# A change to a kernel

A Trainium2 kernel in raw Bass. Each change is traced through the code before it is run; then its result is given, and at the end why.

## The inputs

From the reference program:

~~~python
D_MODEL = 1024
BATCH = 1
SEQ = 256
DEPTH = 1
MIX_WIDTH = D_MODEL
MOBA_HEAD_DIM = 64
MOBA_WIDTH = MIX_WIDTH // 2
MOBA_HEADS = MOBA_WIDTH // MOBA_HEAD_DIM
MOBA_BLOCK = 256
MOBA_TOPK = 3
MOBA_Q_CHUNK = 64
GDN_HEAD_DIM = 128
GDN_WIDTH = MIX_WIDTH - MOBA_WIDTH
GDN_HEADS = GDN_WIDTH // GDN_HEAD_DIM
GDN_CONV = 4
GDN_CHUNK = 64
N_GROUPS = 4
EXPERTS_PER_GROUP = 8
EXPERT_TOPK = 2
EXPERT_FF = D_MODEL // 4
RMS_EPS = 1e-6
IN_SPLITS = (MOBA_WIDTH, MOBA_WIDTH, MOBA_WIDTH, 3 * GDN_WIDTH, GDN_WIDTH, GDN_HEADS, GDN_HEADS)
IN_PROJ_WIDTH = 3 * MOBA_WIDTH + 4 * GDN_WIDTH + 2 * GDN_HEADS
GRID_W = 64
CTX_LEN = 256
HEAD_DIM = 64
A_HEADS = 8
A_KV_HEADS = 2
A_WINDOW = 128
A_BLOCK = 128
B_HEADS = 8
NA_MAX_KH = 8
NA_KW = 16
NA_ROW_BLOCK = 2
A_WIDTH = A_HEADS * HEAD_DIM
A_KV_WIDTH = A_KV_HEADS * HEAD_DIM
B_WIDTH = B_HEADS * HEAD_DIM
MIX_WIDTH_2 = A_WIDTH + B_WIDTH
IN_COLS = A_WIDTH + 2 * A_KV_WIDTH + 3 * B_WIDTH
N_MOD = 6
ROPE_BASE = 10000.0
EPS = 1e-6
def setup_inputs(seed=0):
    out = dict(first_inputs(seed))
    for name, value in second_inputs(seed + 1).items():
        if name != "x":
            out[name + "_2"] = value
    return out
def setup_inputs(seed=0):
    import zlib
    import numpy as np
    out = dict(_drawn_inputs(seed))
    spreads = {}
    factors = {'gdn_norm': 3.549,
     'final_norm': 2.919,
     'b_mod_2': 3.455,
     'norm1_g_2': 6.725,
     'qn_a_2': 8.0,
     'kn_a_2': 8.0,
     'sink_a_2': 8.0,
     'qn_b_2': 8.0,
     'kn_b_2': 8.0,
     'rpb_b_2': 25.646,
     'on_a_2': 13.955,
     'on_b_2': 19.901,
     'norm2_g_2': 3.933}
    for name, (base, spread) in spreads.items():
        noise = np.random.default_rng([zlib.crc32(name.encode()), seed]).standard_normal(out[name].shape)
        drawn = base * np.exp(spread * noise) if base else spread * noise
        out[name] = __import__('jax').numpy.asarray(drawn.astype(out[name].dtype))
    for name, factor in factors.items():
        out[name] = (out[name] * factor).astype(out[name].dtype)
    return out
~~~

## The kernel

This version passes the check below. Parts that the changes do not touch are left out, as marked.

~~~python
from contextlib import ExitStack
import concourse.bass as bass
import numpy as np
from concourse import mybir
F32 = mybir.dt.float32
F32R = mybir.dt.float32r
I32 = mybir.dt.int32
ALU = mybir.AluOpType
ACT = mybir.ActivationFunctionType
AX = mybir.AxisListType.X
P = 128
T = 256
NB = T // P
D = 1024
KD = D // P
EPS = 1e-6
# ... lines 17 to 19 left out
GH, GD = 4, 128
# ... lines 21 to 23 left out
NG, EG, NE, FF = 4, 8, 32, 256
NR = NG + NE
SLOTS = 32
EPG = P // SLOTS
ROUNDS = T // SLOTS
# ... lines 29 to 35 left out
SLOT = 2048
# ... lines 37 to 40 left out
MOD_LEVELS, MOD_DELTA, MOD_MIXED = (0, 1, 2, 3, 4, 5, 6), (7, 8, 9), (10, 11)
def constants():
    cols, at = [], {}
# ... lines 44 to 46 left out
        at[name] = (sum(c.shape[1] for c in cols), a.shape[1])
# ... lines 48 to 64 left out
    put("sumrow", np.tile((i % 32 == 0)[:, None], (1, P)).astype(np.float64))
# ... lines 66 to 82 left out
    put("tie", np.tile(np.concatenate([np.arange(NG, 0, -1), np.arange(EG, 0, -1)])[None], (P, 1)))
    put("epsq", np.full((P, 1), GD * EPS))
    put("epsk", np.full((P, 1), EPS))
    return np.ascontiguousarray(np.concatenate(cols, 1).astype(np.float32)), at
# ... lines 87 to 93 stand in the diff
def two_blocks(nc, consts, where, i, out):
    with ExitStack() as ctx:
        def sb(name, shape, dt=F32):
            return ctx.enter_context(nc.sbuf_tensor(name, shape, dt))
        def sem(name):
            return ctx.enter_context(nc.semaphore(name))
        C = sb("consts", [P, consts.shape[1]])
        def c(name):
            a, n = where[name]
            return C[:, a:a + n]
        ring = sb("ring", [P, NS, SLOT])
        xres = sb("residual", [P, NB, D])
        parts, end = {}, 0
        with ExitStack() as place:
            for name, first, shape in (("hidden_parts", 2048, [P, 2, 2, 512]), ("unit_parts0", 8192, [P, 2, SLOT]),
                                       ("unit_parts1", 13824, [P, 2, SLOT]), ("column_parts", 17920, [P, 2, KD, T]),
                                       ("unit_parts2", 22016, [P, 2, SLOT])):
                if first > end:
                    place.enter_context(nc.sbuf_tensor(f"before_{name}", [P, first - end], F32))
# ... lines 113 to 116 left out
        arena = sb("arena", [P, 28836])
        vc = sb("vec_cols", [P, N_ROWS])
        modT = sb("mod_cols", [P, 48, 2])
        modA = sb("mod_gains", [P, 3, KD])
        wr = sb("w_route", [P, KD, NR])
# ... lines 122 to 126 left out
        col = sb("small", [P, 512])
        def ar(a, *dims):
            n = int(np.prod(dims))
            v = arena[:, a:a + n]
            if len(dims) == 1:
                return v
            names = "abcd"[:len(dims)]
            return v.rearrange(f"p ({' '.join(names)}) -> p {' '.join(names)}", **dict(zip(names[1:], dims[1:])))
# ... lines 135 to 143 left out
        BT = ar(16420, NB, 512)
        kdec, S1, R = ar(17444, GH, P), ar(17956, GH, P), ar(18468, GH, P)
        o = ar(18980, NB, GH, P)
        mS, mE, mP = ar(20004, 2, 384), ar(20772, 2, 384), ar(21540, 2, 384)
        mixT = ar(22308, 8, T)
        mp = ar(24356, 2, 512)
        csil = ar(25380, KD, 32)
        rows = ar(25636, P)
# ... lines 152 to 158 stand in the diff
        Ysb = ar(14848, 2, 512)
        posall, comball = ar(15872, NB, ROUNDS * NE), ar(16384, NB, ROUNDS * NE)
        ffn_bc, fin_bc = ar(16896, D), ar(17920, D)
        rt = ar(18944, 1024)
        sqc = ar(14372, NB, D)
        hnc, hTc = ar(20004, NB, D), ar(22180, KD, T)
        cA = ar(24228, NB, 256)
        cB = ar(24740, NB, 1024)
        hTx = ar(0, KD, T)
        E2, PT2 = ar(20004, 4, 512), ar(22052, 4, 512)
# ... lines 169 to 174 stand in the diff
        qaT, kaT, qbT, kbT = ar(15360, 4, T), ar(16384, 1, T), ar(16640, 4, T), ar(17664, 4, T)
        kcaT, kcbT = ar(18688, 1, T), ar(18944, 4, T)
# ... lines 177 to 181 left out
        PSV = [ctx.enter_context(nc.psum_tensor(f"psv{n}", [P, 512], F32)) for n in range(3)]
        PSA = [ctx.enter_context(nc.psum_tensor(f"psa{n}", [P, 512], F32)) for n in range(3)]
# ... lines 184 to 189 stand in the diff
        s_pad0, s_pad1, s_pad2, s_bias_rows, bias_done = map(sem, ("s_pad0", "s_pad1", "s_pad2", "s_bias_rows", "bias_done"))
        v_ready, v_free, a_ready, a_free = map(sem, ("v_ready", "v_free", "a_ready", "a_free"))
        mod_ready, mod_copied = sem("mod_ready"), sem("mod_copied")
        power_req, power_done, dve_chain, act_chain = map(sem, ("power_req", "power_done", "dve_chain", "act_chain"))
        moe_unit_used, moe_onehots_picked = sem("moe_unit_used"), sem("moe_onehots_picked")
        unit_landed = [sem(f"unit_landed{n}") for n in range(NS)]
        expert_landed = [sem(f"expert_landed{n}") for n in range(MU)]
        unit2_landed = [sem(f"unit2_landed{n}") for n in range(NS)]
        squares_done, rows_normed, pad_done, silu_done, conv_done, qk_squares_done, qk_normed = map(
            sem, ("squares_done", "rows_normed", "pad_done", "silu_done", "conv_done", "qk_squares_done", "qk_normed"))
        log_decay_done, decay_rows_done, decay_exp_done, decay_arg_done, decay_done, csil_ready, csil_done, softplus_req, softplus_done = map(
# ... lines 201 to 203 left out
        moba_max_done, moba_exp_done, moba_probs_done, delta_out_done, first_block_done, attention_added = map(
# ... lines 205 to 207 left out
        moe_onehots_done, moe_tokens_ready, moe_tokens_copied, moe_scatter_ready, moe_scatter_copied, moe_gate_up_done, moe_silu_done, moe_hidden_done, moe_hidden_turned, moe_hidden_copied, moe_down_done, moe_down_copied, moe_sums_ready, moe_sums_added = map(
            sem, ("moe_onehots_done", "moe_tokens_ready", "moe_tokens_copied", "moe_scatter_ready", "moe_scatter_copied", "moe_gate_up_done", "moe_silu_done", "moe_hidden_done", "moe_hidden_turned", "moe_hidden_copied", "moe_down_done",
                  "moe_down_copied", "moe_sums_ready", "moe_sums_added"))
        scores2_done, exps2_done, turned2_done, probs2_copied, heads_squared = map(sem, ("scores2_done", "exps2_done", "turned2_done", "probs2_copied", "heads_squared"))
        upper_done, lower_done, columns_split = map(sem, ("upper_done", "lower_done", "columns_split"))
        qk2_normed, max2_done, sink_req, sink_exp_done, values2_done, values2_copied, heads_divided = map(
            sem, ("qk2_normed", "max2_done", "sink_req", "sink_exp_done", "values2_done", "values2_copied", "heads_divided"))
        mlp_gate_summed, mlp_up_summed = sem("mlp_gate_summed"), sem("mlp_up_summed")
        mlp_bank_ready, mlp_down_done, mlp_gate_done, mlp_hidden_done, mlp_sum_done, result_done, dbg = map(
# ... lines 217 to 222 stand in the diff
        Gc = col[:, 40:48].rearrange("p (b n) -> p b n", b=NB)
        gam = col[:, 48:56].rearrange("p (b n) -> p b n", b=NB)
        bgam = col[:, 56:60]
        nbeta = col[:, 60:68].rearrange("p (b n) -> p b n", b=NB)
# ... lines 227 to 245 left out
        def unit512(lst, w, c0, ncols=512):
            kk = SLOT // ncols
# ... lines 248 to 265 left out
        unit512(pre, w_in2, 1280)
        NPRE = len(pre)
        mslot = [(NPRE + n) % NS if n < NS else n for n in range(MU)]
        def mod_bank(n):
            return PSX[1 if n < MOD_MIXED[0] else n % 2]
        out_banks = (PSA[0], PSA[1], PSA[2], PSX[0])
        def mview(n):
            return ring[:, mslot[n], :] if n < NS else xslot[:, n - NS, :]
        w_gate = i["w_gate"].rearrange("l g e d f -> (l g e) d f")
        w_up = i["w_up"].rearrange("l g e d f -> (l g e) d f")
        w_down = i["w_down"].rearrange("l g e f d -> (l g e) f d")
        def load_expert_unit(sp, n, e0):
            v = mview(n).rearrange("p (e n) -> p e n", e=EPG)
            if n < KD:
                up_half, pair = divmod(n, 4)
                src = (w_gate, w_up)[up_half][bass.ds(e0, EPG), :, :].rearrange("e (p k) f -> p e (k f)", k=KD)
                sp.dma_start(v, src[:, :, pair * 2 * FF:(pair + 1) * 2 * FF]).then_inc(expert_landed[n], 32)
            else:
                half, fc = divmod(n - KD, 2)
                src = w_down[bass.ds(e0, EPG), fc * P:(fc + 1) * P, half * 512:half * 512 + 512]
# ... lines 286 to 309 left out
        SB, TB = (PSA[0], PSA[1], PSA[2], PSV[2]), (PSV[0], PSV[1])
# ... lines 311 to 323 left out
        at = {}
        freed, freed2 = [], []
        @block.tensor
        def _(pe):
# ... lines 328 to 332 left out
            def v_bank():
                nonlocal nv
                nv += 1
                if nv > 3:
                    pe.wait_ge(v_free, nv - 3)
                return PSV[(nv - 1) % 3]
            def a_bank():
                nonlocal na
                na += 1
                if na > 3:
                    pe.wait_ge(a_free, na - 3)
                return PSA[(na - 1) % 3]
            def unit(k=1):
                nonlocal nu
                got = []
                for _ in range(k):
                    pe.wait_ge(unit_landed[nu % NS], 16 * (nu // NS + 1))
                    ncols, src = pre[nu]
                    got.append(slot_view(nu, ncols, src))
# ... lines 352 to 370 stand in the diff
            pe.wait_ge(a_free, na)
            def cols_T(units):
                for pair in range(2):
                    bank = a_bank()
# ... lines 375 to 391 left out
            def mod_products(n):
                if n == 0:
                    pe.wait_ge(csil_done, 1)
                units = unit(2)
                bank = mod_bank(n)
                before = [m for m in range(n) if mod_bank(m) is bank]
                if before:
                    pe.wait_ge(mod_copied, before[-1] + 1)
                for r in range(2):
                    for j in range(4):
                        k = 4 * r + j
                        mm = pe.matmul(bank[32 * j:32 * j + 32, :], csil[:, k, :], units[r][:, j, :],
                                       start=(r == 0), stop=(r == 1))
                mm.then_inc(mod_ready, 1)
                freed.extend([(mod_ready, n + 1)] * 2)
            def mod_sums(n):
                pe.wait_ge(mod_copied, n + 1)
                bank = v_bank()
                for cc in range(4):
                    mm = pe.matmul(bank[:, 2 * cc:2 * cc + 2], mp[:, n % 2, cc * P:(cc + 1) * P], c("sum2"),
                                   start=True, stop=True)
                mm.then_inc(v_ready, 1)
                if n in (4, 5, 10, 11):
                    bank = v_bank()
                    pe.matmul(bank[:], c("sumrow"), mp[:, n % 2, :], start=True, stop=True).then_inc(v_ready, 1)
                at["mod", n] = nv
            def mod_tiles(tiles):
                for m, n in enumerate(tiles):
                    mod_products(n)
                    if m > 0:
                        mod_sums(n - 1)
                mod_sums(tiles[-1])
            for n in range(3):
                cols_T(unit(2))
                if n == 0:
                    pe.wait_ge(s_rows, 16 * len(ROWS))
# ... lines 428 to 606 left out
            for hp in range(2):
                bank = v_bank()
                for hh in range(2):
                    for b in range(NB):
                        mm = pe.transpose(bank[:, hh * T + b * P:hh * T + b * P + P], o[:, b, 2 * hp + hh, :], ident)
                mm.then_inc(v_ready, 1)
            project(out_units[1], 2, 0, 4)
            pe.wait_ge(v_free, nv)
# ... lines 615 to 621 stand in the diff
                for b in blocks:
                    bank = a_bank()
                    for k in range(KD):
                        per = KD // len(units)
                        mm = pe.matmul(bank[:, 0:ncols], hTc[:, k, b * P:(b + 1) * P], units[k // per][:, k % per, :],
                                       start=(k == 0), stop=(k == KD - 1))
                    mm.then_inc(a_ready, 1)
                    at["ctx", n, b] = na
# ... lines 630 to 655 stand in the diff
            pe.matmul(bank[:, 0:NE], c("before"), sel[:, 0, :], start=True, stop=True)
            pe.matmul(bank[:, NE:2 * NE], c("ones"), sel[:, 0, :], start=True, stop=False)
# ... lines 658 to 664 stand in the diff
            trips = value_trips(pe)
            mXT, mCT, mG, mHT, mY, mSc = PSA[0:2], PSV[0], PSV[1], PSV[2], (PSA[2], PSX[0]), (PSX[1], PSV[0])
# ... lines 667 to 721 left out
            def unit2(n):
                pe.wait_ge(unit2_landed[n % NS], 16 * (n // NS + 1))
                ncols, src = post[n]
# ... lines 725 to 930 left out
        def _(sp):
# ... lines 932 to 934 left out
            def stream(first, end):
                for n in range(first, end):
                    ncols, src = pre[n]
                    if n >= NS:
                        sp.wait_ge(*freed[n - NS])
                    sp.dma_start(slot_view(n, ncols, src), src).then_inc(unit_landed[n % NS], 16)
            for name, src in (("attn", v("attn_norm").rearrange("l (c p) -> (l c) p", p=P)),
# ... lines 942 to 944 left out
                              ("on_b", v("on_b_2").rearrange("l (c p) -> (l c) p", p=P)),
# ... lines 946 to 952 stand in the diff
                    stream(0, 2)
            sp.dma_start(brow[:], v("b_mod_2").rearrange("l (n c) -> (l n) c", c=P)).then_inc(s_rows, 16)
            stream(2, 4)
            sp.dma_start(C[:, FIRST:], i["consts"][:, FIRST:]).then_inc(s_const, 16)
            sp.dma_start(head4[:, 0, :], v("A_log").broadcast_to((P, 4))).then_inc(s_small, 16)
            sp.dma_start(head4[:, 1, :], v("dt_bias").broadcast_to((P, 4))).then_inc(s_small, 16)
            for n, name in enumerate(("qn_a_2", "kn_a_2", "qn_b_2", "kn_b_2")):
                sp.dma_start(qkn[:, n, :], v(name).broadcast_to((P, HD))).then_inc(s_small, 16)
            sp.dma_start(sink[:], v("sink_a_2").broadcast_to((P, AH))).then_inc(s_small, 16)
# ... lines 962 to 969 stand in the diff
                    sp.wait_ge(*freed[NPRE - NS + n])
                elif n == NS:
                    sp.wait_ge(out_sum_added, 2 * NB)
                load_expert_unit(sp, n, 0)
            sp.wait_ge(trips_ready, 1)
            trips = value_trips(sp)
            def expert_slot_free(n, t):
                if n == KD - 1:
                    sp.wait_ge(moe_gate_up_done, t + 1)
# ... lines 979 to 1005 left out
        def _(act):
            na = 0
            nch = 0
            def link(ins):
                nonlocal nch
                nch += 1
                ins.then_inc(act_chain, 1)
                act.wait_ge(act_chain, nch)
            def a_take():
                nonlocal na
                na += 1
                act.wait_ge(a_ready, na)
                return PSA[(na - 1) % 3]
            v = lambda name: i[name]
            act.dma_start(C[:, 0:FIRST], i["consts"][:, 0:FIRST]).then_inc(s_ident, 16)
# ... lines 1021 to 1028 stand in the diff
                        b_ = bank[:, kk * T:(kk + 1) * T]
                        if scale is None:
                            ins = act.activation(dst[:, k, :], b_, ACT.Copy)
                        elif shift is None:
                            ins = act.activation(dst[:, k, :], b_, ACT.Copy, scale=scale[:, k:k + 1])
                        else:
                            ins = act.activation(dst[:, k, :], b_, ACT.Identity, scale=scale[:, k:k + 1],
                                                 bias=shift[:, k:k + 1])
                    ins.then_inc(a_free, 1)
# ... lines 1038 to 1070 left out
            for n in range(4):
                bank = a_take()
                act.activation(sq[:, 2 * n:2 * n + 2, :], bank[:].rearrange("p (c t) -> p c t", c=2), ACT.Sqrt,
                               scale=(float(GD) if n < 2 else 1.0),
# ... lines 1075 to 1082 left out
            moba_inputs(1)
            def x_mod(n):
                act.wait_ge(mod_ready, n + 1)
                if n >= 2:
                    act.wait_ge(v_ready, at["mod", n - 2])
                act.activation(mp[:, n % 2, :], mod_bank(n)[:], ACT.Copy).then_inc(mod_copied, 1)
            act.wait_ge(log_decay_done, 2)
            act.activation(gam[:], Gc[:], ACT.Exp).then_inc(decay_exp_done, 1)
            act.wait_ge(decay_arg_done, 1)
            act.activation(kd[:], kd_arg[:], ACT.Exp).then_inc(decay_exp_done, 1)
            act.activation(DU[:], DU[:], ACT.Exp).then_inc(decay_done, 1)
            moba_inputs(2)
            moba_inputs(3)
            for b in range(NB):
                bank = a_take()
                act.activation(z[:, b, :], bank[:], ACT.Silu).then_inc(a_free, 1)
# ... lines 1099 to 1104 left out
            def moba_exp(h):
# ... lines 1106 to 1108 left out
                for b in range(NB):
                    s0, n = b * P, (b + 1) * P
                    ins = act.activation(mE[:, h % 2, s0:s0 + n], mS[:, h % 2, s0:s0 + n], ACT.Exp,
                                         bias=mmax[:, 2 * (h % 2) + b:2 * (h % 2) + b + 1],
                                         accum_out=msum[:, 2 * (h % 2) + b:2 * (h % 2) + b + 1])
# ... lines 1114 to 1126 left out
            act.wait_ge(v_ready, at["E", MH - 1])
            act.dma_start(hnc[:], v("ctx_2").rearrange("a (b p) d -> p (a b) d", p=P)).then_inc(s_ctx, 16)
            for n in MOD_DELTA:
                x_mod(n)
            act.wait_ge(s_ctx, 16)
            act.wait_ge(v_ready, at["Y"])
# ... lines 1133 to 1157 stand in the diff
            mXT, mCT, mG, mY = PSA[0:2], PSV[0], PSV[1], (PSA[2], PSX[0])
            for ahead in (moe_tokens_copied, moe_down_copied):
                act.sem_inc(ahead, 1)
            with act.Fori(0, trips) as t:
                act.wait_ge(moe_gate_up_done, t + 1)
                for half in range(2):
                    act.wait_ge(moe_tokens_ready, 2 * t + 1 + half)
                    act.activation(XT[:, 4 * half:4 * half + 4, :], mXT[half][:].rearrange("p (k s) -> p k s", k=4),
                                   ACT.Copy).then_inc(moe_tokens_copied, 1)
                act.wait_ge(moe_scatter_ready, t + 2)
                act.wait_ge(moe_sums_ready, 4 * t + 1)
                act.activation(CT[:], mCT[:, 0:NB * P], ACT.Copy).then_inc(moe_scatter_copied, 1)
                act.wait_ge(moe_gate_up_done, t + 2)
                act.wait_ge(moe_hidden_done, t + 1)
                act.activation(sg[:], mG[:, 0:FF], ACT.Silu).then_inc(moe_silu_done, 1)
                for half in range(2):
# ... lines 1174 to 1190 stand in the diff
                act.activation(pA[:, b, 0:512].rearrange("p (c v d) -> p v c d", c=4, v=2),
                               bank[:].rearrange("p (v c d) -> p v c d", c=4, v=2), ACT.Copy).then_inc(a_free, 1)
            a_out([pB[:, b, c0:c0 + 512] for c0 in (512, 0, 1024) for b in range(NB)])
# ... lines 1194 to 1213 left out
            for n in range(NT + 2):
                if n < NT:
# ... lines 1216 to 1218 left out
                    act.activation(E2[:, n % 4, :], SB[n % 4][:], ACT.Exp, bias=nm2[:, stat(n):stat(n) + 1],
                                   accum_out=rs2[:, stat(n):stat(n) + 1]).then_inc(exps2_done, 1)
# ... lines 1221 to 1260 left out
        def _(dve):
            nv = nch = nrs = nsq = 0
            vec = nc.vector
            def link(ins):
                nonlocal nch
                nch += 1
                ins.then_inc(dve_chain, 1)
                dve.wait_ge(dve_chain, nch)
            def v_take():
                nonlocal nv
                nv += 1
                dve.wait_ge(v_ready, nv)
                return PSV[(nv - 1) % 3]
            def rsqrt(src, dst, n, scale=None):
                nonlocal nrs
                vec.tensor_scalar(dst, src, 1.0 / n, EPS, ALU.mult, ALU.add).then_inc(power_req, 1)
                nrs += 1
                dve.wait_ge(power_done, nrs)
                if scale is not None:
                    link(vec.tensor_scalar(dst, dst, scale, None, ALU.mult))
            def turned(dst, scale=None, shift=None):
                for kp in (0, 2):
                    bank = v_take()
                    for kk in range(2):
                        k = 2 * kp + kk
                        b_ = bank[:, kk * T:(kk + 1) * T]
                        if scale is None:
                            ins = vec.tensor_copy(dst[:, k, :], b_)
                        elif shift is None:
                            ins = vec.tensor_scalar(dst[:, k, :], b_, scale[:, k:k + 1], None, ALU.mult)
                        else:
                            ins = vec.tensor_scalar(dst[:, k, :], b_, scale[:, k:k + 1], shift[:, k:k + 1],
# ... lines 1293 to 1315 stand in the diff
                return v.unsqueeze(2).broadcast_to((P, v.shape[1], n))
            bank = v_take()
            vec.tensor_copy(vc[:, 0:KD], bank[:, 0:KD]).then_inc(v_free, 1)
# ... lines 1319 to 1345 left out
            dtb = head4[:, 1, :].unsqueeze(1).broadcast_to((P, NB, 4))
            link(vec.tensor_tensor(gt[:, 0], gab[:, :, 0:4], dtb, ALU.add))
# ... lines 1348 to 1353 stand in the diff
                link(vec.reciprocal(sq[:, 4 * n:4 * n + 4, :], sq[:, 4 * n:4 * n + 4, :]))
                vec.tensor_tensor(g[:, 4 * n:4 * n + 4, :], g[:, 4 * n:4 * n + 4, :], sq[:, 4 * n:4 * n + 4, :],
# ... lines 1356 to 1376 left out
            def mod_cols(n):
                bank = v_take()
                vec.tensor_tensor(modT[:, 4 * n:4 * n + 4, :], bank[:, 0:8].rearrange("p (k r) -> p k r", k=4),
                                  bcol[:, 4 * n:4 * n + 4].unsqueeze(2).broadcast_to((P, 4, 2)),
                                  ALU.add).then_inc(v_free, 1)
                if n in (4, 5, 10, 11):
                    which, half = n // 10, n % 2
                    bank = v_take()
                    dve.wait_ge(s_gate, 32)
                    gv = gbc[:, which, half * 512:half * 512 + 512]
                    vec.tensor_tensor(gv, gv, bank[:], ALU.add).then_inc(v_free, 1)
# ... lines 1388 to 1492 left out
            dve.wait_ge(squares_done, nsq)
# ... lines 1494 to 1496 left out
            ins.then_inc(rows_normed, 1)
            for m in range(2 * NB):
                half, b = divmod(m, 2)
# ... lines 1500 to 1512 stand in the diff
                    return v_
# ... lines 1514 to 1517 left out
            sel, lg, gp, ing = f(0, NB, NG, EG), f(64, NB, NR), f(136, NB, NG), f(144, NB, EG)
# ... lines 1519 to 1522 left out
            dn, wi, s8, comb = f(346, NB), f(348, NB, EG), f(364, NB, EG), f(380, NB, NG, EG)
# ... lines 1524 to 1532 stand in the diff
            link(vec.tensor_tensor(gw[:], gw[:], tie_g, ALU.mult))
            link(vec.tensor_reduce(gmw, gw[:], AX, ALU.max))
            link(vec.tensor_tensor(goh[:], gw[:], over(gmw, NG), ALU.is_equal))
# ... lines 1536 to 1561 left out
            vec.tensor_tensor(sel[:], g4, s8.unsqueeze(2).broadcast_to((P, NB, NG, EG)), ALU.mult).then_inc(chosen_done, 1)
            dve.wait_ge(chosen_done, 1)
            bank = v_take()
            self_ = sel.rearrange("p b g e -> p b (g e)")
            link(vec.scalar_tensor_tensor(pos[:], bank[:, 0:2 * NE].rearrange("p (b e) -> p b e", b=NB), 1.0, self_,
# ... lines 1567 to 1579 stand in the diff
            for ahead in (moe_hidden_done, moe_hidden_copied, moe_sums_added):
                dve.sem_inc(ahead, 1)
            with dve.Fori(0, trips) as t:
# ... lines 1583 to 1593 left out
                for half in range(2):
                    for b in range(NB):
# ... lines 1596 to 1598 left out
                        xv = xres[:, b, half * 512:half * 512 + 512]
# ... lines 1600 to 1609 stand in the diff
                vec.tensor_tensor(tabs[:, 2 * n], c("cos").rearrange("p (b d) -> p b d", b=NB),
                                  gain.unsqueeze(1).broadcast_to((P, NB, HD)), ALU.mult)
# ... lines 1612 to 1699 left out
            for n in range(NT + 4):
                if n < NT:
# ... lines 1702 to 1704 left out
                    src = SB[n % 4][:]
# ... lines 1706 to 1803 left out
        def _(pool):
            nrs = 0
            pl = nc.gpsimd
            def power(dst):
                nonlocal nrs
                nrs += 1
                pool.wait_ge(power_req, nrs)
                pl.tensor_tensor(dst, dst, c("neghalf")[:, 0:dst.shape[1]], ALU.pow).then_inc(power_done, 1)
# ... lines 1812 to 1824 stand in the diff
            for dst in (X, Y):
                pl.tensor_copy(dst.rearrange("p b h j -> p (b h) j"), start).then_inc(inverse_started, 1)
            for n in range(LEVELS):
                if n == 0:
                    pool.wait_ge(v_free, at["BT"])
                if n >= 2:
                    pool.wait_ge(v_ready, at["W", n - 2])
                mask = c(f"level{n}").unsqueeze(1).broadcast_to((P, NB * GH, P))
                pl.tensor_tensor(BTm[:, n % 2].rearrange("p b (h j) -> p (b h) j", h=GH),
                                 BT.rearrange("p b (h j) -> p (b h) j", h=GH), mask, ALU.mult).then_inc(level_masked, 1)
# ... lines 1835 to 1842 stand in the diff
                pl.tensor_tensor(bias[b], bias[b], mask, ALU.add).then_inc(bias_done, 1)
            for nh in (2, 2, 8, 8, 8, 8):
                power(rsn[:, 0:2 * nh])
# ... lines 1846 to 1867 left out
~~~

## The check

Each version is built for the chip and then run in the instruction-level simulator with its race detector on. The run must end, and the outputs must be finite and agree with the reference within bounds. A version can fail by a data race, a semaphore race, a deadlock, NaN or inf, wrong values, a read of memory that it has not written, or a refusal by the build. The simulator fills memory that was never written with NaN and refuses most reads of bytes that still belong to an earlier tile.

## Change 1, to the kernel above

~~~diff
--- before.py
+++ after.py
@@ -87,7 +87,7 @@
 ROWS = {}
 _n = 0
 for _name, _k in (("attn", 8), ("norm1", 8), ("norm2", 8), ("on_a", 4), ("on_b", 4), ("conv", TAPS * GQKV),
-                  ("gdn", 1), ("c", 8), ("c_ctx", 8)):
+                  ("gdn", 1), ("c", 8), ("c_ctx", 8), ("ffn", 8)):
     ROWS[_name] = _n
     _n += _k
 N_ROWS = _n
@@ -152,7 +152,7 @@
         padr = ar(25764, 1024)
         gbc = ar(26788, 2, D)
         xslot = ar(0, 4, SLOT)
-        h2, h2T = ar(8192, NB, D), ar(10240, KD, T)
+        h2, xT = ar(8192, NB, D), ar(10240, KD, T)
         XT = ar(12288, KD, P)
         sg, hid, hidT, CT = ar(13312, FF), ar(13568, FF), ar(13824, FF), ar(14080, NB * P)
         Pd, PdC = ar(14336, NB, EPG, SLOTS), ar(14592, NB, EPG, SLOTS)
@@ -169,6 +169,7 @@
         sqo = ar(14336, 2, 512)
         oT, h3T = ar(2048, KD, T), ar(0, KD, T)
         hnx = ar(4096, NB, D)
+        xgain, sqg = ar(8192, NB, D), ar(10240, NB, D)
         onat = ar(4096, NB, D)
         pA = ar(8192, NB, 768)
         pB = ar(9728, NB, 1536)
@@ -184,6 +185,7 @@
         PSX = [ctx.enter_context(nc.psum_tensor(f"psx{n}", [P, 512], F32)) for n in range(2)]
         rpb_pad = nc.dram_tensor("rpb_pad", (BH, 1024), F32, kind="Internal").ap()
         out_sum_ready, out_sum_added = sem("out_sum_ready"), sem("out_sum_added")
+        gained, route_gained, logits_ready, logits_taken = map(sem, ("gained", "route_gained", "logits_ready", "logits_taken"))
         s_ident, s_const, s_gain, s_gate, s_rows, s_small, s_wr = map(sem, ("s_ident", "s_const", "s_gain", "s_gate", "s_rows", "s_small", "s_wr"))
         s_x = [sem(f"s_x{b}") for b in range(NB)]
         s_ctx, s_fin_bc, s_ffn_bc, s_out = map(sem, ("s_ctx", "s_fin_bc", "s_ffn_bc", "s_out"))
@@ -217,6 +219,7 @@
             sem, ("mlp_bank_ready", "mlp_down_done", "mlp_gate_done", "mlp_hidden_done", "mlp_sum_done", "result_done", "dbg"))
         ss = col[:, 0:2]
         rstd = col[:, 4:6]
+        both_ss, both_rstd = col[:, 0:4], col[:, 4:8]
         gab = col[:, 8:24].rearrange("p (b n) -> p b n", b=NB)
         beta = col[:, 24:32].rearrange("p (b n) -> p b n", b=NB)
         gl = col[:, 32:40].rearrange("p (b n) -> p b n", b=NB)
@@ -352,19 +355,28 @@
                     nu += 1
                 return got
             ident = c("ident")
+            def turn_pair(src, kp, bank):
+                for kk in range(2):
+                    for b in range(NB):
+                        k = 2 * kp + kk
+                        mm = pe.transpose(bank[:, kk * T + b * P:kk * T + b * P + P], src[:, b, k * P:(k + 1) * P], ident)
+                return mm
             def turn(src):
                 for kp in range(KD // 2):
-                    bank = v_bank() if kp % 2 == 0 else a_bank()
-                    for kk in range(2):
-                        for b in range(NB):
-                            k = 2 * kp + kk
-                            mm = pe.transpose(bank[:, kk * T + b * P:kk * T + b * P + P],
-                                              src[:, b, k * P:(k + 1) * P], ident)
-                    mm.then_inc(v_ready if kp % 2 == 0 else a_ready, 1)
+                    if kp % 2 == 0:
+                        turn_pair(src, kp, v_bank()).then_inc(v_ready, 1)
+                    else:
+                        turn_pair(src, kp, a_bank()).then_inc(a_ready, 1)
+            def keep_busy(n):
+                for _ in range(n):
+                    pe.matmul(PSX[1][0:32, 0:KD * 32], csil[:, 0, :], csil.rearrange("p k c -> p (k c)"), start=True, stop=True)
+            pe.wait_ge(csil_ready, 1)
+            keep_busy(7)
             pe.wait_ge(s_ident, 16)
             pe.wait_ge(s_gain, 16)
             bank = v_bank()
             pe.transpose(bank[:, 0:KD], rows[0:KD, :], ident[0:KD, 0:KD]).then_inc(v_ready, 1)
+            keep_busy(6)
             pe.wait_ge(rows_normed, 1)
             turn(hn)
             pe.wait_ge(v_free, nv)
@@ -615,7 +627,26 @@
             project(out_units[0], 0, 4, KD)
             project(out_units[0], 1, 4, KD)
             project(out_units[1], 2, 4, KD)
+            route_banks = (PSX[1], PSA[(na + 2) % 3])
+            at["route"] = route_banks
+            def route(k0, k1):
+                for b in range(NB):
+                    for k in range(k0, k1):
+                        mm = pe.matmul(route_banks[b][:, 0:NR], xT[:, k, b * P:(b + 1) * P], wr[:, k, :],
+                                       start=(k == 0), stop=(k == KD - 1))
+                    if k1 == KD:
+                        mm.then_inc(logits_ready, 1)
+            pe.wait_ge(out_sum_added, NB)
+            for kp in range(2):
+                turn_pair(xres, kp, v_bank()).then_inc(v_ready, 1)
             project(out_units[1], 3, 0, KD)
+            pe.wait_ge(v_free, nv)
+            pe.wait_ge(out_sum_added, NB + 1)
+            pe.wait_ge(route_gained, 1)
+            route(0, 4)
+            pe.wait_ge(out_sum_added, 2 * NB)
+            for kp in range(2, 4):
+                turn_pair(xres, kp, v_bank()).then_inc(v_ready, 1)
             for half in range(2):
                 freed.extend([(out_sum_ready, 2 * half + 2)] * 2)
             def ctx_cols(n, units, ncols, blocks=range(NB)):
@@ -630,26 +661,18 @@
                 if b == NB - 1:
                     freed.extend([(a_ready, na)] * len(units))
             pe.wait_ge(rows_normed, 2)
-            pe.wait_ge(out_sum_added, 2 * NB)
-            turn(hnc)
-            hc_at = nv
-            mod_tiles(MOD_MIXED)
-            pe.wait_ge(v_free, hc_at)
+            turn_pair(hnc, 0, a_bank()).then_inc(a_ready, 1)
+            turn_pair(hnc, 1, a_bank()).then_inc(a_ready, 1)
+            pe.wait_ge(v_free, nv)
+            route(4, KD)
+            pe.wait_ge(logits_taken, NB)
+            turn_pair(hnc, 2, a_bank()).then_inc(a_ready, 1)
+            turn_pair(hnc, 3, a_bank()).then_inc(a_ready, 1)
+            mod_products(MOD_MIXED[0])
+            mod_products(MOD_MIXED[1])
             pe.wait_ge(a_free, na)
-            ctx_cols(0, unit(1), 256)
-            pe.wait_ge(rows_normed, 3)
-            turn(h2)
-            pe.wait_ge(v_free, nv)
-            pe.wait_ge(a_free, na)
-            pe.wait_ge(s_wr, 32)
-            bank = v_bank()
-            for b in range(NB):
-                for k in range(KD):
-                    mm = pe.matmul(bank[:, b * NR:(b + 1) * NR], h2T[:, k, b * P:(b + 1) * P], wr[:, k, :],
-                                   start=(k == 0), stop=(k == KD - 1))
-            mm.then_inc(v_ready, 1)
-            kb_units = unit(2)
-            ctx_cols(1, kb_units, 512, (0,))
+            ka_units = unit(1)
+            ctx_cols(0, ka_units, 256, (0,))
             sel = rt[:, 0:NB * NE].rearrange("p (b e) -> p b e", b=NB)
             pe.wait_ge(chosen_done, 1)
             bank = v_bank()
@@ -658,7 +681,11 @@
             pe.matmul(bank[:, NE:2 * NE], c("before"), sel[:, 1, :], start=False, stop=True)
             pe.matmul(bank[:, 2 * NE:3 * NE], c("ones"), sel[:, 0, :], start=True, stop=False)
             pe.matmul(bank[:, 2 * NE:3 * NE], c("ones"), sel[:, 1, :], start=False, stop=True).then_inc(v_ready, 1)
-            ctx_cols(1, kb_units, 512, (1,))
+            ctx_cols(0, ka_units, 256, (1,))
+            mod_sums(MOD_MIXED[0])
+            mod_sums(MOD_MIXED[1])
+            ctx_cols(1, unit(2), 512)
+            pe.wait_ge(rows_normed, 3)
             pe.wait_ge(v_free, nv)
             pe.wait_ge(a_free, na)
             pe.wait_ge(trips_ready, 1)
@@ -946,7 +973,8 @@
                               ("conv", v("conv_w").rearrange("l i (c p) -> (l i c) p", p=P)),
                               ("gdn", v("gdn_norm")),
                               ("c", v("c_2").rearrange("l (c p) -> (l c) p", p=P)),
-                              ("c_ctx", v("c_ctx_2").rearrange("(c p) -> c p", p=P))):
+                              ("c_ctx", v("c_ctx_2").rearrange("(c p) -> c p", p=P)),
+                              ("ffn", v("ffn_norm").rearrange("l (c p) -> (l c) p", p=P))):
                 r0 = ROWS[name]
                 sp.dma_start(rows[r0:r0 + src.shape[0], :], src).then_inc(s_gain if name == "attn" else s_rows, 16)
                 if name == "attn":
@@ -962,8 +990,8 @@
             for which in range(2):
                 c0 = (2 + 3 * which) * D
                 sp.dma_start(gbc[:, which, :], v("b_mod_2")[:, c0:c0 + D].broadcast_to((P, D))).then_inc(s_gate, 16)
-            sp.dma_start(wr[:, :, 0:NG], v("w_group").rearrange("l (p k) g -> p (l k) g", k=KD)).then_inc(s_wr, 16)
-            sp.dma_start(wr[:, :, NG:NR], v("w_router").rearrange("l (p k) g -> p (l k) g", k=KD)).then_inc(s_wr, 16)
+            sp.dma_start(wr[:, :, 0:NG], v("w_group").rearrange("l (k p) g -> p (l k) g", p=P)).then_inc(s_wr, 16)
+            sp.dma_start(wr[:, :, NG:NR], v("w_router").rearrange("l (k p) g -> p (l k) g", p=P)).then_inc(s_wr, 16)
             stream(4, NPRE)
             for n in (*range(NS - 2), *range(NS, MU), NS - 2, NS - 1):
                 if n < NS:
@@ -1021,8 +1049,8 @@
             def squares(src, dst):
                 for b in range(NB):
                     act.activation(dst[:, b, :], src[:, b, :], ACT.Square, accum_out=ss[:, b:b + 1]).then_inc(squares_done, 1)
-            def turned(dst, scale=None, shift=None):
-                for kp in (1, 3):
+            def turned(dst, scale=None, shift=None, pairs=(1, 3)):
+                for kp in pairs:
                     bank = a_take()
                     for kk in range(2):
                         k = 2 * kp + kk
@@ -1133,25 +1161,23 @@
             for b in range(NB):
                 act.activation(sqc[:, b, :], hnc[:, b, :], ACT.Square, accum_out=ss5[:, b:b + 1]).then_inc(squares_done, 1)
             act.wait_ge(out_sum_added, 2 * NB)
+            squares(xres, h2)
             act.dma_start(ffn_bc, v("ffn_norm").broadcast_to((P, D))).then_inc(s_ffn_bc, 16)
             act.dma_start(fin_bc, v("final_norm").unsqueeze(0).broadcast_to((P, D))).then_inc(s_fin_bc, 16)
-            squares(xres, h2)
-            turned(hTc, modA[:, 1, :], modT[:, 0:KD, 1])
-            for n in MOD_MIXED:
-                x_mod(n)
-            act.wait_ge(s_pad2, 16)
+            turned(hTc, modA[:, 1, :], modT[:, 0:KD, 1], pairs=range(KD // 2))
             def a_out(dsts):
                 for dst in dsts:
                     bank = a_take()
                     act.activation(dst, bank[:, 0:dst.shape[1]], ACT.Copy).then_inc(a_free, 1)
-            a_out([cA[:, b, :] for b in range(NB)])
-            turned(h2T)
             act.wait_ge(route_exp_req, 1)
             lg = rt[:, 64:136].rearrange("p (b n) -> p b n", b=NB)
             gp = rt[:, 136:144].rearrange("p (b n) -> p b n", b=NB)
             ing = rt[:, 144:160].rearrange("p (b n) -> p b n", b=NB)
             act.activation(gp[:], gp[:], ACT.Exp)
             act.activation(ing[:], ing[:], ACT.Exp).then_inc(route_exp_done, 1)
+            for n in MOD_MIXED:
+                x_mod(n)
+            a_out([cA[:, b, :] for b in range(NB)])
             a_out([cB[:, b, 0:512] for b in range(NB)])
             act.wait_ge(trips_ready, 1)
             trips = value_trips(act)
@@ -1174,17 +1200,20 @@
                     act.wait_ge(moe_down_done, 2 * t + 1 + half)
                     act.activation(Ysb[:, half, :], mY[half][:], ACT.Copy).then_inc(moe_down_copied, 1)
             act.wait_ge(moe_sums_added, 4 * trips + 1)
+            squares(xres, hnx)
+            for b in range(NB):
+                act.wait_ge(gained, b + 1)
+                act.activation(sqg[:, b, :], xgain[:, b, :], ACT.Square,
+                               accum_out=both_ss[:, 2 + b:3 + b]).then_inc(squares_done, 1)
             act.wait_ge(s_pad2, 16)
             for b in range(NB):
                 for r2 in range(2):
                     src = bass.AP(tensor=rpb_pad.tensor, offset=(7 - 2 * b - r2) * GRID,
                                   ap=[[1, GRID], [1024, BH], [1, T]])
                     act.dma_start(bias[b][GRID * r2:GRID * r2 + GRID], src).then_inc(s_bias_rows, 16)
-            squares(xres, hnx)
-            act.wait_ge(first_block_done, NB)
-            squares(xres, hnx)
             a_out([cB[:, b, 512:1024] for b in range(NB)])
             turned(hTx, modA[:, 0, :], modT[:, 0:KD, 0])
+            act.wait_ge(first_block_done, NB)
             a_out([pA[:, b, 512:768] for b in range(NB)])
             for b in range(NB):
                 bank = a_take()
@@ -1293,23 +1322,15 @@
                                                     ALU.mult, ALU.add)
                     ins.then_inc(v_free, 1)
             def every(v, k):
-                return v if k is None else v.rearrange("p (j k) -> p k j", k=k)
-            def normed(src, dst, gain=None, own=False, apart=None):
+                return v.rearrange("p (j k) -> p k j", k=k)
+            def normed(src, dst):
                 nonlocal nsq
                 nsq += 2
                 dve.wait_ge(squares_done, nsq)
                 rsqrt(ss, rstd, D)
                 for b in range(NB):
-                    if gain is None:
-                        ins = vec.tensor_scalar(dst[:, b, :], src[:, b, :], rstd[:, b:b + 1], None, ALU.mult)
-                    else:
-                        to = dst[:, b, :] if apart is None else dst[:, b, :].rearrange("p (k j) -> p k j", k=apart)
-                        ins = vec.scalar_tensor_tensor(to, every(src[:, b, :], apart), rstd[:, b:b + 1],
-                                                       every(gain, apart), ALU.mult, ALU.mult)
-                    if own:
-                        ins.then_inc(first_block_done, 1)
-                if not own:
-                    ins.then_inc(rows_normed, 1)
+                    ins = vec.tensor_scalar(dst[:, b, :], src[:, b, :], rstd[:, b:b + 1], None, ALU.mult)
+                ins.then_inc(rows_normed, 1)
             def heads(v, n=GH):
                 return v.rearrange("p (h j) -> p h j", h=n)
             def spread(v, n):
@@ -1348,6 +1369,9 @@
             link(vec.scalar_tensor_tensor(gt[:, 1], gt[:, 0], -1.0, gt[:, 0], ALU.mult, ALU.max))
             vec.tensor_scalar(gt[:, 2], gt[:, 0], 0.0, None, ALU.max).then_inc(softplus_req, 1)
             conv(2)
+            dve.wait_ge(s_wr, 32)
+            vec.tensor_tensor(wr[:], wr[:], vc[:, ROWS["ffn"]:ROWS["ffn"] + KD].unsqueeze(2).broadcast_to((P, KD, NR)),
+                              ALU.mult).then_inc(route_gained, 1)
             def qk_norm1(n):
                 dve.wait_ge(a_free, at["sums"] - 2 + 2 * n)
                 dve.wait_ge(silu_done, n + 1)
@@ -1500,13 +1524,14 @@
                 dve.wait_ge(out_sum_ready, m + 1)
                 xv = xres[:, b, half * 512:half * 512 + 512]
                 vec.tensor_tensor(xv, xv, out_banks[m][:], ALU.add).then_inc(out_sum_added, 1)
-            dve.wait_ge(out_sum_added, 2 * NB)
-            turned(hTc, modA[:, 1, :], modT[:, 0:KD, 1])
-            dve.wait_ge(s_ffn_bc, 16)
-            normed(xres, h2, gain=ffn_bc, apart=KD)
-            for n in MOD_MIXED:
-                mod_cols(n)
-            turned(h2T)
+                if b == NB - 1:
+                    for kp in (2 * half, 2 * half + 1):
+                        bank = v_take()
+                        vec.tensor_copy(xT[:, 2 * kp:2 * kp + 2, :],
+                                        bank[:].rearrange("p (k t) -> p k t", k=2)).then_inc(v_free, 1)
+            nsq += 2
+            dve.wait_ge(squares_done, nsq)
+            rsqrt(ss, rstd, D)
             def f(a, *d):
                 v_ = rt[:, a:a + int(np.prod(d))]
                 if len(d) == 1:
@@ -1524,9 +1549,10 @@
             pos, cmax = f(444, NB, NE), f(508, 1)
             tie_g = c("tie")[:, 0:NG].unsqueeze(1).broadcast_to((P, NB, NG))
             tie_e = c("tie")[:, NG:NG + EG].unsqueeze(1).broadcast_to((P, NB, EG))
-            bank = v_take()
-            vec.tensor_copy(lg[:], bank[:, 0:NB * NR].rearrange("p (b n) -> p b n", b=NB)).then_inc(v_free, 1)
-            dve.wait_ge(v_free, nv)
+            for b in range(NB):
+                dve.wait_ge(logits_ready, b + 1)
+                vec.tensor_scalar(lg[:, b, :], at["route"][b][:, 0:NR], rstd[:, b:b + 1], None, ALU.mult).then_inc(logits_taken, 1)
+            dve.wait_ge(logits_taken, NB)
             link(vec.tensor_reduce(gm, lg[:, :, 0:NG], AX, ALU.max))
             link(vec.tensor_tensor(gp[:], lg[:, :, 0:NG], over(gm, NG), ALU.subtract))
             link(vec.tensor_tensor(gw[:], lg[:, :, 0:NG], over(gm, NG), ALU.is_equal))
@@ -1567,13 +1593,21 @@
                                           ALU.add, ALU.mult))
             vec.tensor_reduce(cmax, bank[:, 2 * NE:3 * NE], AX, ALU.max).then_inc(v_free, 1)
             dve.wait_ge(v_free, nv)
-            for r in range(ROUNDS):
-                vec.tensor_scalar(posall[:, :, r * NE:(r + 1) * NE], pos[:], -1.0 - SLOTS * r, None, ALU.add)
-                vec.tensor_copy(comball[:, :, r * NE:(r + 1) * NE], comb.rearrange("p b g e -> p b (g e)"))
             link(vec.tensor_scalar(trips_i[:, 0:1], cmax, float(SLOTS - 1), None, ALU.add))
             link(vec.tensor_scalar(trips_i[:, 0:1], trips_i[:, 0:1], SLOTS.bit_length() - 1, None, ALU.arith_shift_right))
             vec.tensor_scalar(trips_i[:, 1:2], trips_i[:, 0:1], PASSES.bit_length() - 1, None,
                               ALU.logical_shift_left).then_inc(trips_ready, 1)
+            dve.wait_ge(s_ffn_bc, 16)
+            for b in range(NB):
+                ins = vec.scalar_tensor_tensor(h2[:, b, :].rearrange("p (k j) -> p k j", k=KD), every(xres[:, b, :], KD),
+                                               rstd[:, b:b + 1], every(ffn_bc, KD), ALU.mult, ALU.mult)
+            ins.then_inc(rows_normed, 1)
+            for n in MOD_MIXED:
+                mod_cols(n)
+            for r in range(ROUNDS):
+                vec.tensor_scalar(posall[:, :, r * NE:(r + 1) * NE], pos[:], -1.0 - SLOTS * r, None, ALU.add)
+                ins = vec.tensor_copy(comball[:, :, r * NE:(r + 1) * NE], comb.rearrange("p b g e -> p b (g e)"))
+            link(ins)
             dve.wait_ge(trips_ready, 1)
             trips = value_trips(dve)
             mG, mHT, mSc = PSV[1], PSV[2], (PSX[1], PSV[0])
@@ -1600,10 +1634,25 @@
                         vec.tensor_tensor(xv, xv, mSc[b][:], ALU.add).then_inc(moe_sums_added, 1)
             dve.wait_ge(moe_sums_added, 4 * trips + 1)
             dve.wait_ge(s_fin_bc, 16)
-            normed(xres, xres, gain=fin_bc, own=True)
+            for b in range(NB):
+                vec.tensor_tensor(xgain[:, b, :], xres[:, b, :], fin_bc, ALU.mult).then_inc(gained, 1)
+            nsq += 4
+            dve.wait_ge(squares_done, nsq)
+            dve.wait_ge(gained, NB)
+            link(vec.tensor_scalar(both_rstd[:, 0:2], both_ss[:, 0:2], 1.0 / D, EPS, ALU.mult, ALU.add))
+            link(vec.tensor_scalar(both_ss[:, 2:4], both_ss[:, 2:4], 1.0 / D, None, ALU.mult))
+            vec.scalar_tensor_tensor(both_rstd[:, 2:4], both_rstd[:, 0:2], EPS, both_ss[:, 2:4],
+                                     ALU.mult, ALU.add).then_inc(power_req, 1)
+            nrs += 1
+            dve.wait_ge(power_done, nrs)
+            for b in range(NB):
+                ins = vec.tensor_scalar(hnx[:, b, :], xgain[:, b, :], both_rstd[:, 2 + b:3 + b], None, ALU.mult)
+            ins.then_inc(rows_normed, 1)
+            turned(hTx, modA[:, 0, :], modT[:, 0:KD, 0])
+            for b in range(NB):
+                vec.tensor_scalar(xres[:, b, :], xgain[:, b, :], both_rstd[:, b:b + 1], None,
+                                  ALU.mult).then_inc(first_block_done, 1)
             dve.wait_ge(first_block_done, NB)
-            normed(xres, hnx)
-            turned(hTx, modA[:, 0, :], modT[:, 0:KD, 0])
             dve.wait_ge(v_free, nv)
             for n in range(2):
                 gain = qkn[:, n, :]
@@ -1812,13 +1861,13 @@
             pl.memset(csil[:], 0.0).then_inc(csil_ready, 1)
             pl.memset(convin[:, :, 0:TAPS - 1], 0.0).then_inc(pad_done, 1)
             pl.memset(padr[0:BH, :], 0.0).then_inc(s_pad0, 1)
+            pool.wait_ge(s_ident, 16)
+            power(rstd)
             pool.wait_ge(s_pad0, 1)
             pool.dma_start(padr[0:BH, 48:48 + 15 * 64].rearrange("h (r c) -> h r c", c=64)[:, :, 0:31],
                            i["rpb_b_2"].rearrange("l h r c -> (l h) r c")).then_inc(s_pad1, 16)
             pool.wait_ge(s_pad1, 16)
             pool.dma_start(rpb_pad, padr[0:BH, :]).then_inc(s_pad2, 16)
-            pool.wait_ge(s_ident, 16)
-            power(rstd)
             pool.wait_ge(s_const, 16)
             pool.wait_ge(qk_normed, 2)
             start = c("ident").unsqueeze(1).broadcast_to((P, NB * GH, P))
@@ -1835,8 +1884,7 @@
             power(rsg)
             power(rs5[:, 0:2])
             power(rstd)
-            power(rstd)
-            power(rstd)
+            power(both_rstd)
             pool.wait_ge(s_bias_rows, 64)
             for b in range(NB):
                 mask = c("columns")[:, b * T:(b + 1) * T].unsqueeze(1).broadcast_to((P, BH, T))
~~~

### Trace

1. Hunks in order.
- `ROWS` gains `("ffn", 8)`.
- `h2T` is renamed `xT`, at arena 10240.
- `xgain` (8192) and `sqg` (10240) are added.
- Four semaphores are added.
- `both_ss` and `both_rstd` cover col 0:4 and 4:8.
- PE gets `turn_pair` and `keep_busy` (csil, PSX[1]).
- PE gets `route` (PSX[1], one PSA bank, xT, wr).
- PE's context and modulation order is rebuilt (PSA, PSX, mp).
- SP loads the ffn rows, and `wr` in `(k p)` layout.
- ACT `turned` takes `pairs`. `x_mod` and the cA output move after the exponentials, and a `s_pad2` wait is removed there.
- ACT squares after the experts are reordered. `first_block_done` is waited for later.
- DVE `normed` is simplified, `wr` is multiplied by the gain, and xT copies, logits scaling, late h2, late mod_cols and a combined second norm are added.
- Pool moves one `power(rstd)` forward and replaces the last two by `power(both_rstd)`.

2. Do the ffn rows fit, and does the wait count match?
Row groups are 8+8+8+4+4+48+1+8+8 = 97 if TAPS·GQKV is 48. Adding 8 gives 105, within 128.
`s_rows` gets one increment per name other than attn (9) plus `brow`, which is 10 DMAs. PE waits `16 * len(ROWS)` = 160. These agree.
The copy of the remaining `vc` columns is left out.

3. Is `keep_busy` legal and ordered?
`csil` is 8×32 = 256 columns. The output is `PSX[1][0:32, 0:256]`, fp32, 1 KiB in one bank.
The zeros come from `pl.memset(csil[:], 0.0).then_inc(csil_ready, 1)`, and PE waits for 1.
The real csil needs vector columns that PE transposes only after these matmuls, and the Trainium skill says matmuls complete in program order. Later PSX[1] products are on PE too. The suspicion does not hold.

4. Do `wr`, its gain and `xT` use one layout?
`wr[p,k]` holds input row 128k+p. The gain column k holds element 128k+p. `turn_pair` turns columns k·128 to k·128+127 of xres.
The row factor is applied later by `vec.tensor_scalar(lg[:, b, :], ..., rstd[:, b:b + 1], ...)`, so the algebra matches.
DVE waits `s_wr` 32 before the multiply, and PE waits `route_gained` 1 before reading.

5. Are the route banks free?
Block 0 uses PSX[1], last used by tile 9, whose sums wait `mod_copied` 10. Block 1 uses PSA[(na+2)%3].
Before `route(0, 4)`, PE waits `out_sum_added` 3, so out banks PSA[0], PSA[1] and PSA[2] have been read.
The next two `a_bank()` calls take (na)%3 and (na+1)%3. The third would take the route bank, and `pe.wait_ge(logits_taken, NB)` stands before it.
Tile 11 uses PSX[1] after that same wait. Tile 10 uses PSX[0], after `out_sum_added` 4. The banks are clean.

6. Can the xT exchange lock up?
DVE adds m=0 and m=1, making out_sum_added 2. PE turns pairs 0 and 1, and DVE copies them.
PE has already issued the projection for m=2 and then does m=3. DVE reaches 3 and then 4, and PE turns pairs 2 and 3.
ACT's squares of xres wait for 4, then feed DVE's `rsqrt`, and `logits_taken` reaches 2. There is no cycle.
Earlier occupants of arena 10240..12288 are in left-out lines and are not judged.

7. Does the new place of `mod_sums(10)` keep `mp` alive?
`mp = ar(24356, 2, 512)` is 24356..25380, so `mp[:, 0, :]` is 24356..24868.
`cA = ar(24228, NB, 256)` is 24228..24740, so `cA[:, 0, :]` is 24228..24484 and `cA[:, 1, :]` is 24484..24740.
The first 128 columns of `mp[:, 0]`, at 24356..24484, are the second half of cA block 0. The next 256 are all of cA block 1.

8. The two sides, run by hand.
ACT does `x_mod(10)`: it waits `mod_ready` 11 and v_ready at tile 8, writes `mp[:, 0]`, and mod_copied becomes 11. `x_mod(11)` writes `mp[:, 1]`, and mod_copied becomes 12.
Then `a_out([cA[:, b, :] for b in range(NB)])` waits only for `a_ready` of context column block 0 and writes 24228..24484.
PE does `mod_products(10)`, `mod_products(11)`, `pe.wait_ge(a_free, na)` and `ctx_cols(0, ka_units, 256, (0,))`, which raises that `a_ready`. It then waits `chosen_done`, issues the prefix matmuls and `ctx_cols(0, ..., (1,))`.
Only then comes `mod_sums(10)`, reading `mp[:, 0, cc * P:(cc + 1) * P]`.

9. Does anything order that read against the cA write?
`mod_sums(10)` waits `mod_copied` 11, which precedes the cA write on ACT, and `v_free` through `v_bank`.
`chosen_done` depends on `route_exp_done`, raised before `x_mod(10)` on ACT.
`ctx_cols` of block 1 needs `a_free` only for a bank three takes back, not block 0's copy. No wait covers it in either direction.
In the old order `mod_tiles(MOD_MIXED)` stood before `ctx_cols(0, ...)`, so the `a_ready` that admitted the cA write came after the mp reads. That protection is gone.
PE reading `mp[:, 0]` while ACT writes `cA[:, 0]` is an unordered pair. If ACT goes first, the gate and shift sums of tile 10 take context data.

10. Was the removed `act.wait_ge(s_pad2, 16)` needed too?
`padr = ar(25764, 1024)` is 25764..26788. `cB = ar(24740, NB, 1024)` puts block 1 at 25764.
`a_out([cB[:, b, 0:512] ...])` writes 25764..26276.
Pool's `dma_start(rpb_pad, padr[0:BH, :])` reads those bytes on the first BH partitions, and its completion is only `s_pad2`.
The remaining ACT wait on it comes after the expert loop, later than this write. Pool's later printed work does not wait for it, and issuing is not completion. This is a second unordered pair, though far apart in time.

11. The rest, briefly.
`cB[:, 0, 0:512]` at 24740..25252 also meets mp, but `ctx_cols(1, ...)` follows both `mod_sums`, so it is ordered.
For the second norm, rsqrt((ms+eps)·(ms'/(ms+eps)+eps)) is formed as `both_rstd[:, 0:2]`·EPS + ms', which is right. Its inputs are chained.
`gained` orders xgain, and xres is rewritten only after ACT's squares, through `squares_done`.

12. Weighing: the mp/cA overlap exists on every schedule, since no semaphore joins the two accesses. The padr/cB pair is a second case of the same kind. Wrong tile 10 sums would be a consequence. No deadlock or illegal operand was found. The forecast is that the race detector reports ACT's cA write against PE's mp read, or the padr pair.

Verdict before the run: it fails with a data race (chance of passing: 4 in 100).

### Result

The version failed with a data race.

~~~text
RaceCondition: Single-core race (core 0)
WRITE(arena) without proper synchronization with prior op WRITE(arena) which is Activation instruction #111, but this WRITE is only synchronized with Activation instructions through #108.
Prior Instruction I-3762 : ACT Activation wait:S[v_ready]>=65 out=[dt.float32@arena_set+24356:[[28836, 128], [1, 512]]] in=[dt.float32@psx0_set:[[512, 128], [1, 512]], 0, 1, 0] func=ActivationFunctionType.Copy  update:S[mod_copied]++1
Current Instruction I-3767 : ACT Activation wait:S[a_ready]>=49 out=[dt.float32@arena_set+24228:[[28836, 128], [1, 256]]] in=[dt.float32@psa0_set:[[512, 128], [1, 256]], 0, 1, 0] func=ActivationFunctionType.Copy  update:S[a_free]++1
~~~

## Trying a fix

Steps 7 to 9 found this fault. I-3762 is `x_mod(10)` writing `mp[:, 0]` at 24356; I-3767 writes `cA[:, 0]` at 24228, 256 wide, after `a_ready` 49 alone. A wait for the tile 10 sums orders both writes and the read; step 10's `s_pad2` wait is missing too.

~~~diff
--- before.py
+++ after.py
@@ -1178,5 +1178,7 @@
             for n in MOD_MIXED:
                 x_mod(n)
+            act.wait_ge(v_ready, at["mod", MOD_MIXED[0]])
             a_out([cA[:, b, :] for b in range(NB)])
+            act.wait_ge(s_pad2, 16)
             a_out([cB[:, b, 0:512] for b in range(NB)])
             act.wait_ge(trips_ready, 1)
~~~

The tile 10 sums follow `mod_copied` 11 and read `mp[:, 0]`, so their `v_ready` count orders both cA writes. PE reaches them without the cA copies: `a_free` was drained before both context banks, and DVE frees the V banks. `s_pad2` comes from Pool's early DMA and covers the padr bytes. No cycle is visible. The remaining risk is a fault hidden behind this one, likely among the left-out occupants of xT, the small columns or the expert tail. Chance of passing: 73 in 100.

The patched version passed the check.

The run confirms that the two waits satisfy the check; neither was tested alone, and the version was not run on a chip. For the reported pair the patch cures the fault for the check. The wait at `at["mod", MOD_MIXED[0]]` also orders PE's read of `mp[:, 0]`. It gives up the overlap of the `cA` copies with the tile 10 sums. Issuing `mod_sums(MOD_MIXED[0])` before the first `ctx_cols` is another place, but DVE takes the V banks in order, so `mod_cols(MOD_MIXED[0])` would have to move ahead of its take of the prefix bank; that was not run. The try's sentence "Steps 7 to 9 found this fault" is false for the reported pair: they found the overlap and PE's unordered read, not the two ACT writes.

## Why change 1 failed

The deciding rule of the check shows in the message: off TensorE, a second compute write to the same bytes needs a semaphore path from the first one's completion or an explicit drain, even on one engine. An `a_ready` raised before PE first waits for `mod_copied` 11 carries no such path.

Before the change, `mod_tiles(MOD_MIXED)` stood ahead of `ctx_cols(0, ...)`, so the `mod_copied` waits reached ACT through `a_ready`, and PE's reads of `mp` were finished as well.

On a chip. This kernel was not run on a chip.

The trace in hindsight. Steps 7 to 9 decided it: the overlap, and an `a_ready` raised before any PE wait that covers the tile 10 copy.

Step 12: "reports ACT's cA write against PE's mp read, or the padr pair" is false. The reported pair is two ACT writes, which no step examined.

Step 9: "the gate and shift sums of tile 10" is false. Tile 10 starts at column 5120 = 5·1024, the gate part alone.

The PE read in steps 8 and 9 follows from printed lines but is not in the message. Neither is the padr/cB pair in step 10, which also assumes that no left-out line waits for `s_pad2` on the way to the cB write. The patched version orders both, and neither has a report of its own.

Steps 2 and 6 left the `vc` copy and earlier arena users to left-out lines.

To carry over, for the check. When consumers of an aliased scratch area move past a matmul whose semaphore admits the next writer of those bytes, intersect the arena ranges and follow that wait back to both the earlier write and its readers; for the check, include writes on the same engine.
